# A change to a kernel

A Trainium2 kernel in Tile. Each change is traced through the code before it is run; then its result is given, and at the end why.

## The reference

~~~python
import jax, jax.numpy as jnp
from jax import lax
import numpy as np
D_MODEL = 1024
BATCH = 1
SEQ = 1024
DEPTH = 1
N_MIXERS = 2
D_FF = 4 * D_MODEL
EPS = 1e-6
GLA_HEADS = 4
GLA_DK = D_MODEL // 2
GLA_DV = D_MODEL
GLA_HEAD_K = GLA_DK // GLA_HEADS
GLA_HEAD_V = GLA_DV // GLA_HEADS
GLA_GATE_RANK = 16
GLA_GATE_NORM = 16.0
GLA_CHUNK = 64
GLA_IN = 2 * GLA_DK + 2 * GLA_DV + GLA_GATE_RANK
FOX_HEADS = 16
FOX_HEAD_DIM = D_MODEL // FOX_HEADS
FOX_BLOCK = 128
FOX_IN = 3 * D_MODEL + FOX_HEADS + D_MODEL
kernel_name = "gla_fox_interleaved_hybrid"
def rms_norm(x, g):
    xf = x.astype(jnp.float32)
    y = xf * lax.rsqrt(jnp.mean(xf * xf, axis=-1, keepdims=True) + EPS)
    return (y * g.astype(jnp.float32)).astype(x.dtype)
def sqrelu_mlp(h, w1, w2):
    return jnp.square(jax.nn.relu(h @ w1)) @ w2
def gla_mixer(h, w_in, w_gk_up, b_gk, g_onorm, w_out):
    B, S, _ = h.shape
    C = GLA_CHUNK
    N = S // C
    proj = h @ w_in
    q, k, v, r, gk_low = jnp.split(
        proj, [GLA_DK, 2 * GLA_DK, 2 * GLA_DK + GLA_DV, 2 * GLA_DK + 2 * GLA_DV], axis=-1)
    log_a = jax.nn.log_sigmoid((gk_low @ w_gk_up + b_gk).astype(jnp.float32)) / GLA_GATE_NORM
    def to_chunks(t, dh):
        return t.astype(jnp.float32).reshape(B, N, C, GLA_HEADS, dh).transpose(1, 0, 3, 2, 4)
    qc = to_chunks(q, GLA_HEAD_K) * (GLA_HEAD_K ** -0.5)
    kc = to_chunks(k, GLA_HEAD_K)
    vc = to_chunks(v, GLA_HEAD_V)
    gc = to_chunks(log_a, GLA_HEAD_K)
    causal = jnp.tril(jnp.ones((C, C), dtype=bool))
    def step(state, inp):
        qb, kb, vb, gb = inp
        b = jnp.cumsum(gb, axis=-2)
        o_inter = jnp.einsum('bhck,bhkv->bhcv', qb * jnp.exp(b), state)
        diff = b[:, :, :, None, :] - b[:, :, None, :, :]
        decay = jnp.exp(jnp.where(causal[:, :, None], diff, -jnp.inf))
        attn = jnp.einsum('bhik,bhjk,bhijk->bhij', qb, kb, decay)
        o_intra = jnp.einsum('bhij,bhjv->bhiv', attn, vb)
        b_last = b[:, :, -1:, :]
        k_dec = kb * jnp.exp(b_last - b)
        state = state * jnp.exp(b_last[:, :, 0, :])[..., None] + jnp.einsum('bhck,bhcv->bhkv', k_dec, vb)
        return state, o_inter + o_intra
    state0 = jnp.zeros((B, GLA_HEADS, GLA_HEAD_K, GLA_HEAD_V), jnp.float32)
    _, o = lax.scan(step, state0, (qc, kc, vc, gc))
    o = o.transpose(1, 0, 3, 2, 4).reshape(B, S, GLA_HEADS, GLA_HEAD_V).astype(h.dtype)
    o = rms_norm(o, g_onorm).reshape(B, S, GLA_DV)
    return (o * jax.nn.silu(r)) @ w_out
def fox_mixer(h, w_in, b_f, g_q, g_k, w_out):
    B, S, _ = h.shape
    H, Dh = FOX_HEADS, FOX_HEAD_DIM
    nb = S // FOX_BLOCK
    proj = h @ w_in
    q, k, v, f_logit, o_gate = jnp.split(
        proj, [D_MODEL, 2 * D_MODEL, 3 * D_MODEL, 3 * D_MODEL + H], axis=-1)
    q = rms_norm(q.reshape(B, S, H, Dh), g_q).transpose(0, 2, 1, 3)
    k = rms_norm(k.reshape(B, S, H, Dh), g_k).transpose(0, 2, 1, 3)
    v = v.reshape(B, S, H, Dh).transpose(0, 2, 1, 3)
    log_f = jax.nn.log_sigmoid((f_logit + b_f).astype(jnp.float32))
    c = jnp.cumsum(log_f, axis=1).transpose(0, 2, 1)
    scale = Dh ** -0.5
    key_pos = jnp.arange(S)
    q_blocks = q.reshape(B, H, nb, FOX_BLOCK, Dh).transpose(2, 0, 1, 3, 4)
    c_blocks = c.reshape(B, H, nb, FOX_BLOCK).transpose(2, 0, 1, 3)
    def attend(args):
        qb, cq, blk = args
        s = jnp.einsum('bhqd,bhkd->bhqk', qb, k).astype(jnp.float32) * scale
        s = s + cq[..., None] - c[:, :, None, :]
        q_pos = blk * FOX_BLOCK + jnp.arange(FOX_BLOCK)
        s = jnp.where(key_pos[None, :] <= q_pos[:, None], s, -jnp.inf)
        p = jax.nn.softmax(s, axis=-1)
        return jnp.einsum('bhqk,bhkd->bhqd', p.astype(v.dtype), v)
    o = lax.map(attend, (q_blocks, c_blocks, jnp.arange(nb)))
    o = o.transpose(1, 0, 3, 2, 4).reshape(B, S, D_MODEL)
    return (o * jax.nn.sigmoid(o_gate)) @ w_out
def setup_inputs(seed: int = 0) -> dict:
    key = jax.random.key(seed)
    ks = jax.random.split(key, 24)
    f32 = jnp.float32
    nrm = lambda k, shape, fan_in: jax.random.normal(k, shape, f32) * (fan_in ** -0.5)
    gain = lambda k, n: 1.0 + 0.05 * jax.random.normal(k, (n,), f32)
    return {
        "x": jax.random.normal(ks[0], (BATCH, SEQ, D_MODEL), f32),
        "l0_norm_mix": gain(ks[1], D_MODEL),
        "l0_w_in": nrm(ks[2], (D_MODEL, GLA_IN), D_MODEL),
        "l0_w_gk_up": nrm(ks[3], (GLA_GATE_RANK, GLA_DK), GLA_GATE_RANK),
        "l0_b_gk": 0.1 * jax.random.normal(ks[4], (GLA_DK,), f32),
        "l0_g_onorm": gain(ks[5], GLA_HEAD_V),
        "l0_w_out": nrm(ks[6], (GLA_DV, D_MODEL), GLA_DV),
        "l0_norm_ffn": gain(ks[7], D_MODEL),
        "l0_w_ff1": nrm(ks[8], (D_MODEL, D_FF), D_MODEL),
        "l0_w_ff2": nrm(ks[9], (D_FF, D_MODEL), D_FF),
        "l1_norm_mix": gain(ks[10], D_MODEL),
        "l1_w_in": nrm(ks[11], (D_MODEL, FOX_IN), D_MODEL),
        "l1_b_f": jax.random.uniform(ks[12], (FOX_HEADS,), f32, 1.0, 5.0),
        "l1_g_q": gain(ks[13], FOX_HEAD_DIM),
        "l1_g_k": gain(ks[14], FOX_HEAD_DIM),
        "l1_w_out": nrm(ks[15], (D_MODEL, D_MODEL), D_MODEL),
        "l1_norm_ffn": gain(ks[16], D_MODEL),
        "l1_w_ff1": nrm(ks[17], (D_MODEL, D_FF), D_MODEL),
        "l1_w_ff2": nrm(ks[18], (D_FF, D_MODEL), D_FF),
        "final_norm": gain(ks[19], D_MODEL),
    }
def reference(x, l0_norm_mix, l0_w_in, l0_w_gk_up, l0_b_gk, l0_g_onorm, l0_w_out,
              l0_norm_ffn, l0_w_ff1, l0_w_ff2,
              l1_norm_mix, l1_w_in, l1_b_f, l1_g_q, l1_g_k, l1_w_out,
              l1_norm_ffn, l1_w_ff1, l1_w_ff2, final_norm):
    layers = (
        (l0_norm_mix, (l0_w_in, l0_w_gk_up, l0_b_gk, l0_g_onorm, l0_w_out), l0_norm_ffn, l0_w_ff1, l0_w_ff2),
        (l1_norm_mix, (l1_w_in, l1_b_f, l1_g_q, l1_g_k, l1_w_out), l1_norm_ffn, l1_w_ff1, l1_w_ff2),
    )
    mixers = (gla_mixer, fox_mixer)
    for i in range(DEPTH):
        norm_mix, mix_params, norm_ffn, w1, w2 = layers[i]
        x = x + mixers[i % N_MIXERS](rms_norm(x, norm_mix), *mix_params)
        x = x + sqrelu_mlp(rms_norm(x, norm_ffn), w1, w2)
    return rms_norm(x, final_norm)
_drawn_inputs = setup_inputs
def setup_inputs(seed=0):
    import zlib
    import numpy as np
    out = dict(_drawn_inputs(seed))
    spreads = {}
    factors = {}
    for name, (base, spread) in spreads.items():
        noise = np.random.default_rng([zlib.crc32(name.encode()), seed]).standard_normal(out[name].shape)
        drawn = base * np.exp(spread * noise) if base else spread * noise
        out[name] = __import__('jax').numpy.asarray(drawn.astype(out[name].dtype))
    for name, factor in factors.items():
        out[name] = (out[name] * factor).astype(out[name].dtype)
    return out
~~~

## The kernel

This version passes the check below. Parts that the changes do not touch are left out, as marked.

~~~python
from contextlib import ExitStack
import concourse.bass as bass
import concourse.tile as tile
from concourse import mybir
from concourse._compat import with_exitstack
from concourse.masks import make_identity
F32 = mybir.dt.float32
F32R = mybir.dt.float32r
BF16 = mybir.dt.bfloat16
U16 = mybir.dt.uint16
I32 = mybir.dt.int32
AF = mybir.ActivationFunctionType
ALU = mybir.AluOpType
P = 128
T = 1024
D = 1024
KT = D // P
TT = T // P
H = 4
DV = 256
# ... lines 21 to 34 left out
def hybrid_trunk(ctx: ExitStack, tc: tile.TileContext, x, xT, w_head, w_r, w_gk, w_up,
# ... lines 36 to 39 left out
    dram = ctx.enter_context(tc.tile_pool(name="dram", bufs=1, space=bass.MemoryType.DRAM))
# ... lines 41 to 44 left out
    def new(tag, dtype=F32):
        count[0] += 1
        pool_ = ps if tag in ("mm", "gl") else sb
        return pool_.tile(SHAPE.get(tag, [P, 1024]), dtype, tag=tag, bufs=BUFS[tag], name=f"{tag}{count[0]}")
    def f32(ap):
        return ap.bitcast(F32)
    def mm(o, w, m, start, stop, partial=False):
        pe.matmul(o, w, m, start=start, stop=stop, skip_group_check=partial)
    def mm3(o, whi, wlo, mhi, mlo, start, stop, partial=False):
        mm(o, whi, mhi, start, False, partial)
        mm(o, whi, mlo, False, False, partial)
        mm(o, wlo, mhi, False, stop, partial)
    last = {}
    def split(hi, lo, src):
        last["split"] = act.activation(hi, src, AF.Copy)
        last["low"] = dve.tensor_tensor(lo, src, f32(hi), op=ALU.subtract)
# ... lines 61 to 67 left out
    one, eps, nb_gk = vec[:, 22:23], vec[:, 23:24], vec[:, 24:28]
# ... lines 69 to 76 left out
    top = sb.tile([P, 8 * H], F32, name="top")
    def rstd_of(y, ss, n, cnt):
        m, t = new("st")[:, 0:n], new("st")[:, 0:n]
        act.activation(y, ss, AF.Ln, scale=1.0 / cnt, bias=eps)
        act.activation(y, y, AF.Exp, scale=-0.5)
        dve.tensor_scalar(m, ss, -0.5 / cnt, -0.5 * EPS, op0=ALU.mult, op1=ALU.add)
        if n == 1:
            dve.scalar_tensor_tensor(t, y, y, m, op0=ALU.mult, op1=ALU.mult)
        else:
            dve.tensor_tensor(t, y, y, op=ALU.mult)
            dve.tensor_tensor(t, t, m, op=ALU.mult)
        dve.scalar_tensor_tensor(y, t, 1.5, y, op0=ALU.add, op1=ALU.mult)
    def bc(ap, shape):
        return ap.to_broadcast(shape)
    def run(general):
        stat = {n: sb.tile([P, w], F32, tag=n, bufs=1, name=f"{n}{int(general)}")
                for n, w in dict(ss1=8, rstd1=8, ss2=8, rstd2=8, rstd3=8, tok=32, est=96).items()}
        ss1, rstd1, ss2, rstd2, rstd3 = (stat[n] for n in ("ss1", "rstd1", "ss2", "rstd2", "rstd3"))
        r_sq, r_qs, r_neg, r_ss = (stat["tok"][:, 8 * n:8 * n + 8] for n in range(4))
        e_in, e_out, e_mid = (stat["est"][:, 32 * n:32 * n + 32].rearrange("p (h c) -> p h c", c=TT) for n in range(3))
        def half(hf):
# ... lines 98 to 106 stand in the diff
                return f
            if s_form:
                return (("11", ()), ("t", (("t", "21", ADD, "22"),)), ("t", (("t", "t", SUB, "11"), ("21", "11", SUB, "21"))),
                        ("t", (("t", "12", SUB, "t"),)), ("21", ()), ("12", ()), ("22", ()))
            return (("11", ()), ("t", (("t", "12", SUB, "11"),)), ("t", (("t", "22", SUB, "t"), ("12", "22", SUB, "12"))),
                    ("22", ()), ("12", ()), ("21", ()), ("t", (("t", "21", SUB, "t"),)))
        def kl(tile_):
            return tile_.rearrange("p (k l t) -> p k l t", k=2, l=2)
        class Side:
            def __init__(self, s_form, blocks, eng, temp, made=None, late=False):
                self.s_form, self.form, self.blocks, self.eng, self.temp, self.made = (
                    s_form, form(s_form, late), blocks, eng, temp, made)
                self.first, self.late = lambda n, kh: None, late
            def ap(self, name, kp, n):
                if name == "t" and "t" not in self.blocks:
                    self.blocks["t"] = self.temp()
                return self.blocks[name](kp, n)
            def sums(self, n):
                for kp in (0, 2):
# ... lines 126 to 132 stand in the diff
                out = []
                for kh in range(2):
                    if not self.form[n][1]:
                        self.first(n, kh)
                    v = kl(new("big", F32R))
                    split(v[:, :, 0, :], v[:, :, 1, :], self.ap(self.form[n][0], 2 * kh, 2))
                    out.append(v)
                if self.made:
                    self.made(n, out)
                return out
        def in_tile(tile_):
            v = tile_.rearrange("p (k t) -> p k t", t=512)
            return lambda kp, n: v[:, kp:kp + n, :]
        def in_pair(units):
            vs = [u.rearrange("p (k t) -> p k t", t=512) for u in units]
            return lambda kp, n: vs[kp // 2][:, kp % 2:kp % 2 + n, :]
        W_TAGS = {True: {"11": "wa", "21": "wa", "22": "wb", "12": "wb"},
                  False: {"11": "wb", "12": "wa", "22": "wa", "21": "wb"}}
        def weight_side(s_form, src, eng, first_tag=None, late=False):
            side = Side(s_form, {}, eng, lambda: in_pair([new("wa"), new("wa")]), late=late)
            def load(name):
                tag = first_tag if first_tag and name == "11" else W_TAGS[s_form][name]
                units = [new(tag), new(tag)]
                side.blocks[name] = in_pair(units)
                for kh in range(2):
                    src(int(name[0]) - 1, int(name[1]) - 1, kh, units[kh])
            side.load = load
            return side
# ... lines 161 to 163 left out
        def step(n, lhs, rhs, sink, by_lane=False, between={}, fine=False):
# ... lines 165 to 174 left out
            if by_lane:
                for lane in range(4):
                    for kp in range(4):
                        product(lane, kp)
                        for f in between.get((lane, kp), ()):
                            f()
            elif fine:
                for kp in range(4):
                    for lane in range(4):
                        product(lane, kp)
            else:
                for kh in range(2):
                    for lane in range(4):
                        product(lane, 2 * kh)
                        product(lane, 2 * kh + 1)
        def chunks_of(plan, ops, hooks, sinks, last_by_lane=False, turns={}):
            def operand(i, at):
                which, order = plan[i][2], plan[i][4]
                w, x_ = plan[i][which], plan[i][1 - which]
                made = {}
                for turn in turns.get((i, at), ("W", "n", "x", "X") if which == 0 else ("x", "X", "W", "n")):
                    if callable(turn):
                        turn()
                    elif turn == "x":
                        x_.sums(order[at])
                    elif turn == "X":
                        made[1 - which] = x_.split(order[at])
                    elif turn == "w":
# ... lines 203 to 209 stand in the diff
                if i < len(plan):
                    w = plan[i][plan[i][2]]
                    for name in names[w.s_form]:
                        w.load(name)
            if not ops:
                ops.append(operand(0, 0))
            for i, (_, _, _, sink, order) in enumerate(plan):
                for at, n in enumerate(order):
                    for f in hooks.get((i, at), ()):
                        f()
                    cur = ops.pop(0)
                    if at == 5:
# ... lines 222 to 228 stand in the diff
                        f()
                    here = {k[2:]: v for k, v in hooks.items() if len(k) == 4 and k[:2] == (i, at)}
                    final_step = last_by_lane and (i, at) == (len(plan) - 1, 6)
                    step(n, *cur, sinks.get((i, at), sink), bool(here) or final_step, here, (i, at) in fine_steps)
        fine_steps = set()
        def from_qk(a, b, kh, dst):
            kt = 4 * b + 2 * kh
            d3 = dst.rearrange("p (k f) -> p k f", k=2)
            nc.sync.dma_start(d3[:, :, 0:P], w_head[0, kt // 2].rearrange("p (k n) -> p k n", k=2)[:, :, a * P:a * P + P])
            for k in range(2):
                nc.sync.dma_start(d3[:, k, P:].rearrange("p (h c) -> p h c", c=P),
                                  w_head[1:H, a][:, :, (kt + k) * P:(kt + k + 1) * P].rearrange("h p c -> p h c"))
        def from_v(a, b, kh, dst):
            kt = 4 * b + 2 * kh
            d3 = dst.rearrange("p (k f) -> p k f", k=2)
            for i in range(2):
                h = 2 * a + i
                if h == 0:
                    s3 = w_head[0, kt // 2].rearrange("p (k n) -> p k n", k=2)[:, :, 256:512]
                else:
                    s3 = w_head[h, 2 + b][:, 2 * kh * DV:(2 * kh + 2) * DV].rearrange("p (k n) -> p k n", k=2)
                nc.sync.dma_start(d3[:, :, i * DV:i * DV + DV], s3)
# ... lines 251 to 258 stand in the diff
        xq = Side(False, {}, dve, pair_temp, made=lambda n, tiles: n not in (0, 5) and keep(n, tiles), late=True)
        def scaled(raw, kt):
            return act.activation(raw, raw, AF.Copy, scale=g_mix[:, kt:kt + 1])
        def scaled_split(hi, lo, raw, kt, on_act=True):
            g = g_mix[:, kt:kt + 1]
            if on_act:
                act.activation(hi, raw, AF.Copy, scale=g)
            else:
                dve.tensor_scalar(hi, raw, g, None, op0=ALU.mult)
            dve.scalar_tensor_tensor(lo, raw, g, f32(hi), op0=ALU.mult, op1=ALU.subtract)
        def load_x(name):
            i, j = int(name[0]) - 1, int(name[1]) - 1
            units = [new("vx"), new("vx")]
            xq.blocks[name] = in_pair(units)
            for kh in range(2):
                nc.sync.dma_start(units[kh].rearrange("p (k t) -> p k t", k=2), x_piece(4 * i + 2 * kh, 2, j))
        def scale_x(kh, *names):
            for name in names:
                for kp in (2 * kh, 2 * kh + 1):
                    raw, kt = xq.blocks[name](kp, 1)[:, 0, :], 4 * (int(name[0]) - 1) + kp
                    if name == "11":
                        op = dve.tensor_scalar(raw, raw, g_mix[:, kt:kt + 1], None, op0=ALU.mult)
                    else:
                        op = scaled(raw, kt)
                    if name != "21":
                        order_after(tc, op, last[{"11": "low", "12": "split", "22": "sums"}[name]], wait=False)
        def first():
# ... lines 286 to 288 left out
            with tc.high_priority():
                for kt in range(4):
                    kh, k = kt // 2, kt % 2
                    xr, wr = xq.blocks["11"](kt, 1)[:, 0, :], wqk.blocks["11"](kt, 1)[:, 0, :]
# ... lines 293 to 297 left out
                for kt in range(4):
                    kh, k = kt // 2, kt % 2
                    xr, wr = xq.blocks["11"](kt, 1)[:, 0, :], wqk.blocks["11"](kt, 1)[:, 0, :]
# ... lines 301 to 307 left out
        ops_a = [first()]
# ... lines 309 to 324 left out
        def split_up():
            order_after(tc, act.activation(wus, wur, AF.Copy), last["split"], wait=False)
# ... lines 327 to 329 left out
        box = {}
# ... lines 331 to 336 left out
        def token_rms(ts):
            for t in ts:
                xr = new("g4")
                nc.sync.dma_start(xr, x[t * P:(t + 1) * P, :])
                order_after(tc, act.activation(xr, xr, AF.Square, accum_out=ss1[:, t:t + 1]), last["split"], wait=False)
# ... lines 342 to 348 left out
        def qk_view(a, h):
            if (a, h // 2) not in qk:
                qk[a, h // 2] = new("hq")
            return qk[a, h // 2][:, (h % 2) * T:(h % 2) * T + T]
        def qk_into(n, lane, p_):
            d = qk_view(int(PART[n][0]) - 1, lane)[:, half(int(PART[n][1]) - 1)]
            with tc.high_priority():
                if n in (3, 4, 5):
                    op = dve.tensor_tensor(d, p_, d, op=ALU.add)
                    if n == 5 and lane:
                        order_after(tc, op, last["s1" if lane == 1 else "s1_low"], wait=False)
                else:
                    op = act.activation(d, p_, AF.Copy)
                    if n == 0:
                        order_after(tc, op, last["split"], wait=False)
        v = {}
        def v_into(n, lane, p_):
            a, e = int(PART[n][0]) - 1, int(PART[n][1]) - 1
            t = 4 * e + lane
            if t not in v:
                v[t] = new("vx")
            d, r = v[t][:, half(a)], r_sq[:, t:t + 1]
            with tc.high_priority():
                if n in (3, 4, 5):
                    dve.scalar_tensor_tensor(d, p_, r, d, op0=ALU.mult, op1=ALU.add)
                else:
# ... lines 375 to 392 stand in the diff
            u = new("g4")
            dg, rbc = u[:, 0:512], u[:, 512:1024]
            pb = new("mm")
            for c in range(4):
                cs = slice(c * P, c * P + P)
                dve.tensor_scalar(dg[:, cs], ident, rstd1[:, hf * 4 + c:hf * 4 + c + 1], None, op0=ALU.mult)
                mm(pb[:, cs], ones, dg[:, cs], True, True)
            act.activation(rbc, pb, AF.Copy)
            if hf == 0:
                box["gk"] = new("g4", F32R)
            raw, gk = box["raw"][hf], box["gk"][:, half(hf)]
            dst = raw if hf == 0 else dg
            dve.tensor_tensor(dst, raw, rbc, op=ALU.mult)
            act.activation(gk, dst, AF.Copy)
            dve.tensor_tensor(gk[64:128, :], dst[64:128, :], f32(gk[64:128, :]), op=ALU.subtract)
        def chunks(ap):
            return ap.rearrange("p (c t) -> p c t", t=P)
        def gate_in(h, hf, bank_tag):
            zp = new(bank_tag)
            mm(zp, wus[:, h * P:(h + 1) * P], box["gk"][:, half(hf)], True, True)
            u = new("g4")
            l, r = u[:, 0:512], u[:, 512:1024]
            act.activation(l, zp, AF.Abs, bias=b_gk[:, h:h + 1])
            act.activation(r, zp, AF.Relu, scale=-1.0, bias=nb_gk[:, h:h + 1])
            box["u", h, hf] = l, r
        def gate(h, hf):
            l, r = box.pop(("u", h, hf))
            order_after(tc, act.activation(l, l, AF.Exp, scale=-1.0), last["split"], wait=False)
# ... lines 421 to 425 left out
        def prep_fast(h, hf):
            a_, w = gate(h, hf)
            a, c4 = chunks(a_), slice(4 * hf, 4 * hf + 4)
            qh, kh = (qk_view(n, h)[:, half(hf)] for n in range(2))
            act.activation(e_in[:, h, c4].unsqueeze(2), a[:, :, MID:MID + 1], AF.Exp, scale=-GN)
            pool.tensor_copy(top[:, 8 * h + 4 * hf:8 * h + 4 * hf + 4].unsqueeze(2), a[:, :, P - 1:P])
            dve.tensor_tensor(chunks(w), a, bc(a[:, :, MID:MID + 1], [P, 4, P]), op=ALU.subtract)
            act.activation(a_, w, AF.Exp, scale=GN)
            act.activation(w, w, AF.Exp, scale=-GN)
            pool.tensor_copy(e_out[:, h, c4].unsqueeze(2), chunks(w)[:, :, P - 1:P])
            dve.tensor_tensor(qh, w, qh, op=ALU.mult)
            dve.tensor_tensor(kh, a_, kh, op=ALU.mult)
        at_general = {}
        def prep_general(h, hf):
# ... lines 440 to 444 left out
            at = at_general[hf, h // 2][:, half(h % 2)]
# ... lines 446 to 482 left out
        ops_c = {}
        def operands(c, bank_tag="gl"):
            ah, kd = (new("wa", F32R) for _ in range(2))
            hs, ls = slice(0, 512), slice(512, 1024)
            if general:
                for pair in range(2):
                    src = at_general[c // 4, pair].rearrange("p (h c t) -> p h c t", h=2, c=4)[:, :, c % 4, :]
                    split(two(ah[:, hs], pair), two(ah[:, ls], pair), src)
            else:
                dp = new(bank_tag)
                for h in range(H):
                    kc, qc = (qk_view(n, h)[:, c * P:c * P + P] for n in (1, 0))
                    mm(dp[:, h * P:(h + 1) * P], kc, qc, True, True)
                at = new("at")
                dve.tensor_tensor(chunks(at), chunks(dp), bc(cmask, [P, 4, P]), op=ALU.mult)
                split(ah[:, hs], ah[:, ls], at)
            kp = new(bank_tag)
            for h in range(H):
                pe.transpose(kp[:, h * P:(h + 1) * P], qk_view(1, h)[:, c * P:c * P + P], ident)
            split(kd[:, hs], kd[:, ls], kp)
            ops_c[c] = ah, kd
        def v_split(c):
            vh = [new("wb", F32R) for _ in range(2)]
            for pair in range(2):
                split(vh[pair][:, 0:512], vh[pair][:, 512:1024], v[c][:, half(pair)])
# ... lines 508 to 514 stand in the diff
            for h in range(H):
                mm3(s_[h // 2][:, (h % 2) * DV:(h % 2) * DV + DV], *hl_of(kd, h, P), *hl_of(v[c][h // 2], h % 2, DV), True, True)
            if not general:
                pool.tensor_tensor(e_mid[:, :, c:c + 1], e_out[:, :, c:c + 1], e_in[:, :, c + 1:c + 2], op=ALU.mult)
            if c == 0:
                state["Z"] = new("g4")
            Z = state["Z"]
            S = new("g4")
            with tc.high_priority():
                for pair in range(2):
                    zs = half(pair)
                    if c == 0:
                        dve.tensor_copy(Z[:, zs], s_[pair])
                    for h in (2 * pair, 2 * pair + 1):
                        vs = slice(h * DV, h * DV + DV)
                        if c:
                            g = e_out[:, h, c:c + 1] if general else e_mid[:, h, c - 1:c]
# ... lines 532 to 539 stand in the diff
            on, st = new("g4"), new("st")
            ss, y, m, t2 = (st[:, 4 * n:4 * n + 4] for n in range(4))
            o = [new("gl") for _ in range(2)]
            for h in range(H):
                d = o[h // 2][:, (h % 2) * DV:(h % 2) * DV + DV]
# ... lines 545 to 551 stand in the diff
                    act.activation(on[:, vs], o[h // 2][:, (h % 2) * DV:(h % 2) * DV + DV], AF.Square, accum_out=ss[:, h:h + 1])
                act.activation(y, ss, AF.Ln, scale=r_ss[:, c:c + 1], bias=eps)
                act.activation(y, y, AF.Exp, scale=-0.5)
                dve.tensor_scalar(m, ss, r_ss[:, c:c + 1], EPS, op0=ALU.mult, op1=ALU.add)
                dve.tensor_tensor(t2, y, y, op=ALU.mult)
                dve.scalar_tensor_tensor(t2, t2, -0.5, m, op0=ALU.mult, op1=ALU.mult)
                dve.scalar_tensor_tensor(y, t2, 1.5, y, op0=ALU.add, op1=ALU.mult)
                for h in range(H):
# ... lines 560 to 611 stand in the diff
        xq_split = xq.split
        xq.first = lambda n, kh: scale_x(kh, *{5: ("21",), 1: ("11", "12"), 2: ("22",)}.get(n, ()))
        def remember(n):
            xlive[n] = xq_split(n)
# ... lines 616 to 622 stand in the diff
        def gk_first_out():
            u, pg = new("g4"), box["raw"][0]
            box["raw"] = [u[:, 0:512]]
            act.activation(u[:, 0:512], pg, AF.Copy)
        def x12_load():
            box["x12"] = [new("raw"), new("g4")]
            for kh in range(2):
                nc.sync.dma_start(box["x12"][kh].rearrange("p (k t) -> p k t", k=2), x_piece(2 * kh, 2, 1))
        def x12_split():
            for kh in range(2):
                raw, hi, lo = box["x12"][kh], new("g4", F32R), new("g4" if kh else "raw", F32R)
# ... lines 634 to 652 stand in the diff
            hooks.update({(1, 0, 2, 3): (g(gate_in, 0, 0, "mm"), g(gate_in, 1, 0, "mm")),
                          (1, 0, 3, 3): (g(gate_in, 2, 0, "mm"),),
                          (1, 1, 0, 1): (g(gate_in, 3, 0, "mm"), g(prep_fast, 0, 0)),
# ... lines 656 to 684 stand in the diff
                dve.tensor_reduce(over[:, 0:1], top, axis=mybir.AxisListType.X, op=ALU.max)
                dve.tensor_scalar(over[:, 1:2], over[:, 0:1], RANGE, None, op0=ALU.is_gt)
                pf = new("gl")
                mm(pf[:, 0:1], ones, over[:, 1:2], True, True)
                dve.tensor_copy(flag, pf[:, 0:1])
            if general:
                if c % 4 == 0:
                    for h in range(H):
                        prep_general(h, c // 4)
# ... lines 694 to 717 stand in the diff
        def from_up(c):
            def bring(a, b, kh, dst):
                for k in range(2):
                    k0 = (4 * b + 2 * kh + k) * P
                    nc.sync.dma_start(dst[:, k * 512:k * 512 + 512].rearrange("p (f j) -> p f j", j=P),
                                      w_ff1[8 * c + 4 * a:8 * c + 4 * a + 4, :, k0:k0 + P].rearrange("f p j -> p f j"))
            return bring
        def from_down(c):
            def bring(a, b, kh, dst):
                f0 = 8 * c + 4 * a + 2 * kh
                nc.sync.dma_start(dst.rearrange("p (k n) -> p k n", k=2),
                                  w_ff2[f0:f0 + 2, :, half(b)].rearrange("k p n -> p k n"))
# ... lines 730 to 734 left out
        def onto_x1(n, lane, p_):
            e, dh = int(PART[n][0]) - 1, int(PART[n][1]) - 1
            xd = x1[4 * e + lane][:, half(dh)]
            with tc.high_priority():
                return dve.tensor_tensor(xd, p_, xd, op=ALU.add)
# ... lines 740 to 760 left out
        def transposed(hf, kts):
            for kt in kts:
# ... lines 763 to 765 left out
                p_ = new("mm")
# ... lines 767 to 794 left out
        class Stored:
            s_form = False
            def sums(self, n):
                pass
            def split(self, n):
                out = []
                for kh in range(2):
                    w = new("big", F32R)
                    nc.sync.dma_start(w.bitcast(F32), xw[n][kh])
                    out.append(kl(w))
                return out
# ... lines 806 to 841 left out
        def norm_after(last, e):
            def then(n, lane, p_):
# ... lines 844 to 850 left out
        hooks = {(0, 5, 3, 1): (0, (0, 1)), (0, 5, 3, 3): (0, (2, 3)), (0, 6, 0, 3): (0, (4, 5)), (0, 6, 1, 3): (0, (6, 7)),
                 (1, 0, 2, 3): (1, (0, 1)), (1, 0, 3, 1): (1, (2, 3)), (1, 0, 3, 3): (1, (4, 5)), (1, 1, 0, 1): (1, (6, 7))}
        hooks = {k: (g(transposed, *w),) for k, w in hooks.items()}
        hooks[0, 0, 3, 3] = (g(outputs_T, TT - 1, "mm"),)
# ... lines 855 to 872 left out
def lay_out(inputs):
# ... lines 874 to 878 left out
    wq, wk, wv, wr, wg = (w_in[:, a:b] for a, b in ((0, 512), (512, 1024), (1024, 2048), (2048, 3072), (3072, 3088)))
# ... lines 880 to 888 left out
    w_r = wr.reshape(KT, P, 8, P).transpose(2, 1, 0, 3).reshape(8, P, 1024)
# ... lines 890 to 912 left out
~~~

## The check

Each version is built for the chip and then run in the instruction-level simulator with its race detector on. The run must end, and the outputs must be finite and agree with the reference within bounds. A version can fail by a data race, a semaphore race, a deadlock, NaN or inf, wrong values, a read of memory that it has not written, or a refusal by the build. The simulator fills memory that was never written with NaN and refuses most reads of bytes that still belong to an earlier tile. Tile gives a tile its slot at its first write; tiles of one tag take their slots in the order in which the code first writes them, while other ready work may be reordered; a deadlock over slots is found when the kernel is built. The race detector takes semaphore waits and drains, with what follows from them, as order. Queue order serves between TensorE's matmuls and transposes, except in the row-tile case below; on another engine it does not order a compute instruction's write after an earlier compute instruction's read, whatever the distance. It also counts as data races, when nothing orders them, two engines on one PSUM bank and 32-partition quadrant, reads included; two matmuls from different row tiles of one tiling mode into one bank and quadrant; and two Pool instructions in which different Q7 cores both read or both write the same 16 partitions, the cores being counted from each operand's start partition. A wait on an engine's compute instruction covers its earlier compute instructions. Most reads of SBUF or PSUM bytes last written under another tensor's name are refused, padding included.

## Change 1, to the kernel above

~~~diff
--- before.py
+++ after.py
@@ -98,9 +98,14 @@
             return slice(hf * 512, hf * 512 + 512)
         BANK = "UVUVUWU"
         USUAL, PLAIN = (0, 1, 2, 3, 4, 5, 6), (0, 5, 1, 2, 3, 4, 6)
+        R_FIRST, R_LAST = (0, 5, 2, 4, 6), (1, 3)
         PART = ("11", "22", "12", "12", "22", "11", "21")
         ADD, SUB = ALU.add, ALU.subtract
         def form(s_form, late):
+            if late == "r":
+                return {0: ("11", ()), 5: ("12", ()), 4: ("21", ()), 6: ("22", ()), 1: ("t", ()),
+                        2: ("11", (("t", "21", ADD, "22"), ("21", "11", SUB, "21"), ("11", "t", SUB, "11"))),
+                        3: ("12", (("12", "12", SUB, "11"),))}
             if late:
                 f = [list(e) for e in form(s_form, False)]
                 f[4][1], f[2][1] = f[2][1][1:], f[2][1][:1]
@@ -126,7 +131,7 @@
                     self.first(n, kp // 2)
                     for o, x_, op, y_ in self.form[n][1]:
                         op = self.eng.tensor_tensor(*(self.ap(b, kp, 2) for b in (o, x_, y_)), op=op)
-                        if n == 4 and self.late:
+                        if n == 4 and self.late is True:
                             order_after(tc, op, last["low"], wait=False)
                         last["sum"] = op
             def split(self, n):
@@ -203,7 +208,7 @@
                         w.sums(order[at])
                     elif turn == "W":
                         made[which] = w.split(order[at])
-                    elif at < 6:
+                    elif at + 1 < len(order):
                         w.sums(order[at + 1])
                 return made[0], made[1]
             def load(i, names):
@@ -222,7 +227,7 @@
                         load(i + 1, {True: ("11", "12"), False: ("11", "12", "22")})
                     if at == 6:
                         load(i + 1, {True: ("21", "22"), False: ("21",)})
-                    nxt = (i, at + 1) if at < 6 else (i + 1, 0)
+                    nxt = (i, at + 1) if at + 1 < len(order) else (i + 1, 0)
                     if nxt[0] < len(plan):
                         ops.append(operand(*nxt))
                     for f in hooks.get((i, at, "then"), ()):
@@ -251,8 +256,7 @@
         def x_piece(kt, n, hf):
             return xT[kt * P:(kt + n) * P, half(hf)].rearrange("(k p) t -> p k t", p=P)
         wqk = weight_side(True, from_qk, dve, late=True)
-        xv = [[dram.tile([P, 2048], F32, name=f"xv{n}{kh}{int(general)}") for kh in range(2)] for n in range(8)]
-        X12 = 7
+        xv = [[dram.tile([P, 2048], F32, name=f"xv{n}{kh}{int(general)}") for kh in range(2)] for n in range(7)]
         def keep(n, tiles):
             for kh in range(2):
                 nc.sync.dma_start(xv[n][kh], tiles[kh].rearrange("p k l t -> p (k l t)").bitcast(F32))
@@ -375,18 +379,18 @@
                     box["v"] = act.activation(d, p_, AF.Copy, scale=r)
         class KeptX:
             s_form = False
-            def __init__(self):
-                self.tiles = {}
+            def __init__(self, again=()):
+                self.tiles, self.again = {}, again
             def sums(self, n):
                 pass
             def split(self, n):
                 out = self.tiles[n] = [kl(new("big", F32R)) for _ in range(2)]
                 for kh in range(2):
-                    if n in (0, 5):
+                    if n in self.again:
                         split(out[kh][:, :, 0, :], out[kh][:, :, 1, :], xq.blocks["21" if n else "11"](2 * kh, 2))
                     else:
                         nc.sync.dma_start(out[kh].rearrange("p k l t -> p (k l t)").bitcast(F32), xv[n][kh])
-                if n in (0, 5):
+                if n in self.again:
                     keep(n, out)
                 return out
         def spread_rms(hf):
@@ -508,7 +512,7 @@
             v[c] = vh
         def hl_of(tile_, h, w):
             return [tile_[:, l * 512 + h * w:l * 512 + h * w + w] for l in range(2)]
-        state = {}
+        state, normed_o = {}, {}
         def new_state(c):
             kd = ops_c[c][1]
             s_ = [new("gl") for _ in range(2)]
@@ -532,8 +536,8 @@
                             dve.scalar_tensor_tensor(Z[:, vs], Z[:, vs], g, s_[pair][:, (h % 2) * DV:(h % 2) * DV + DV],
                                                      op0=ALU.mult, op1=ALU.add)
                         g = one if general else e_mid[:, h, c:c + 1]
-                        dve.tensor_scalar(S[:, vs], Z[:, vs], g, None, op0=ALU.mult)
-            state["next"] = S
+                        pool.tensor_scalar(S[:, vs], Z[:, vs], g, None, op0=ALU.mult)
+            state["S"] = S
         def outputs(c):
             ah = ops_c[c][0]
             S = state.get("S")
@@ -545,7 +549,6 @@
                 mm3(d, *hl_of(ah, h, P), *hl_of(v[c][h // 2], h % 2, DV), True, c == 0)
                 if c:
                     mm(d, qk_view(0, h)[:, c * P:c * P + P], S[:, h * DV:h * DV + DV], False, True)
-            state["S"] = state.get("next")
             with tc.high_priority():
                 for h in range(H):
                     vs = slice(h * DV, h * DV + DV)
@@ -560,52 +563,66 @@
                     vs = slice(h * DV, h * DV + DV)
                     dve.scalar_tensor_tensor(on[:, vs], o[h // 2][:, (h % 2) * DV:(h % 2) * DV + DV], y[:, h:h + 1],
                                              rr[c][:, vs], op0=ALU.mult, op1=ALU.mult)
-            ops_c[c] = on
+            normed_o[c] = on
         def outputs_T(c, bank_tag):
-            on = ops_c.pop(c)
+            on = normed_o.pop(c)
             for j in range(2):
                 tp = new(bank_tag)
                 for h in range(H):
                     pe.transpose(tp[:, h * P:(h + 1) * P], on[:, h * DV + j * P:h * DV + j * P + P], ident)
                 for pair in range(2):
                     act.activation(pair_cols(j, pair, c), two(tp, pair), AF.Copy, scale=g_on[:, j:j + 1])
-        wr, wraw, rr, xt_, rbank = {}, {}, {}, {}, {}
-        PLAIN_AT = {(0, 0): 0, (1, 0): 5, (1, 1): 3, (0, 1): X12}
-        def load_wr(a, kq, tag):
-            raw = new(tag)
+        rr, rbank, xt_, wr, stage = {}, {}, {}, {}, {}
+        rw = [dram.tile([P, T], F32, name=f"rw{t}{int(general)}") for t in range(TT)]
+        def silu(t, d, z, tmp):
+            act.activation(tmp, z, AF.Exp, scale=r_neg[:, t:t + 1])
+            act.activation(tmp, tmp, AF.Ln, bias=one)
+            act.activation(tmp, tmp, AF.Exp, scale=-1.0)
+            dve.scalar_tensor_tensor(d, z, r_qs[:, t:t + 1], tmp, op0=ALU.mult, op1=ALU.mult)
+        def r_into(n, lane, p_):
+            a, e = int(PART[n][0]) - 1, int(PART[n][1]) - 1
+            t = 4 * e + lane
+            if n != 5 and lane % 2 == 0:
+                stage[n, lane // 2] = new("raw" if n in (0, 4) else "g4")
+            d = stage[0 if n == 5 else n, lane // 2][:, half(lane % 2)]
+            if n in (0, 2, 4):
+                with tc.high_priority():
+                    act.activation(d, p_, AF.Copy)
+            elif n == 5:
+                with tc.high_priority():
+                    dve.tensor_tensor(d, p_, d, op=ALU.add)
+                silu(t, d, d, p_)
+            else:
+                silu(t, d, p_, d)
+            if n:
+                nc.sync.dma_start(rw[t][:, half(a)], d)
+        def from_r(a, b, kh, dst):
             for k in range(2):
-                nc.sync.dma_start(raw[:, half(k)].rearrange("p (f c) -> p f c", c=P),
-                                  w_r[4 * a:4 * a + 4, :, (2 * kq + k) * P:(2 * kq + k + 1) * P].rearrange("f p c -> p f c"))
-            wraw[a, kq] = raw
-        def split_wr(a, kq):
-            raw = wraw.pop((a, kq))
-            w = kl(new("big", F32R))
-            split(w[:, :, 0, :], w[:, :, 1, :], raw.rearrange("p (k f) -> p k f", k=2))
-            wr[a, kq] = w
-        def load_xt(t, i):
+                k0 = (4 * b + 2 * kh + k) * P
+                nc.sync.dma_start(dst[:, half(k)].rearrange("p (f c) -> p f c", c=P),
+                                  w_r[4 * a:4 * a + 4, :, k0:k0 + P].rearrange("f p c -> p f c"))
+        def load_xt(t, n):
             u = new("wb", F32R)
             u3 = u.rearrange("p (k c) -> p k c", c=P)
             for kh in range(2):
-                src = xv[PLAIN_AT[i, t // 4]][kh].rearrange("p (k t) -> p k t", t=512)
+                src = xv[n][kh].rearrange("p (k t) -> p k t", t=512)
                 nc.sync.dma_start(u3[:, 4 * kh:4 * kh + 4, :].bitcast(F32), src[:, :, (t % 4) * P:(t % 4) * P + P])
-            xt_[t, i] = u3
+            xt_[t, n] = u3
+        def load_r(t):
+            rr[t] = new("big")
+            nc.sync.dma_start(rr[t][:, 0:T], rw[t])
         def r_part(t, n):
-            a, i = (((0, 0), (1, 0), (1, 1), (0, 1)) if t else ((0, 0), (0, 1), (1, 0), (1, 1)))[n]
-            if i == 0:
-                rbank[a] = new("mm")
-            u = xt_[t, i]
-            for k in range(4):
-                kt = 4 * i + k
-                w = wr[a, kt // 2][:, kt % 2]
-                mm3(rbank[a], u[:, 2 * k, :], u[:, 2 * k + 1, :], w[:, 0, :], w[:, 1, :], kt == 0, kt == 7)
-            if i == 1:
-                if t not in rr:
-                    rr[t] = new("raw")
-                s, p_ = rr[t][:, half(a)], rbank[a]
-                act.activation(s, p_, AF.Exp, scale=r_neg[:, t:t + 1])
-                act.activation(s, s, AF.Ln, bias=one)
-                act.activation(s, s, AF.Exp, scale=-1.0)
-                dve.scalar_tensor_tensor(s, p_, r_qs[:, t:t + 1], s, op0=ALU.mult, op1=ALU.mult)
+            if n == R_LAST[0]:
+                rbank[t] = new("mm")
+            u, p_ = xt_.pop((t, n)), rbank[t]
+            for kp in range(4):
+                w = wr[n][kp // 2][:, kp % 2]
+                mm3(p_, u[:, 2 * kp, :], u[:, 2 * kp + 1, :], w[:, 0, :], w[:, 1, :], n == R_LAST[0] and kp == 0,
+                    n == R_LAST[1] and kp == 3, True)
+            d = rr[t][:, half(int(PART[n][0]) - 1)]
+            with tc.high_priority():
+                dve.tensor_tensor(d, p_, d, op=ALU.add)
+            silu(t, d, d, rr[t][:, T:T + 512])
         def g(f, *args):
             return lambda: f(*args)
         xlive = {}
@@ -616,7 +633,7 @@
             return xlive[n]
         xq.split = remember
         xlive[0] = ops_a[0][1]
-        xk = KeptX()
+        xk, xr_ = KeptX((0, 5)), KeptX()
         def gk_first():
             pg = gk_rows(new("mm"), range(KT), lambda kt, hl: xlive[0 if kt < 4 else 5][kt % 4 // 2][:, kt % 2, hl, :], True, True)
             box["raw"] = [pg]
@@ -634,19 +651,24 @@
                 for k in range(2):
                     scaled_split(hi[:, half(k)], lo[:, half(k)], raw[:, half(k)], 2 * kh + k)
                 box["x12"][kh] = hi, lo
-                d = xv[X12][kh].rearrange("p (k l t) -> p k l t", k=2, l=2)
-                for hl in range(2):
-                    nc.sync.dma_start(d[:, :, hl, :], f32(box["x12"][kh][hl]).rearrange("p (k t) -> p k t", k=2))
         def gk_second(part):
             if part == 0:
                 box["raw"].append(gk_rows(new("mm"), range(4, KT), lambda kt, hl: xk.tiles[3][kt % 4 // 2][:, kt % 2, hl, :], True, False))
             else:
                 gk_rows(box["raw"][1], range(4), lambda kt, hl: box["x12"][kt // 2][hl][:, half(kt % 2)], False, True)
         wv = weight_side(True, from_v, dve, late=True)
+        wR = weight_side(True, from_r, pool, late="r")
+        def r_last():
+            for n in R_LAST:
+                wr[n] = wR.split(n)
+                load_xt(4, n)
+            load_r(0)
+            load_r(4)
         fine_steps.add((0, 0))
         hooks = {(0, 1): (gk_first,), (0, 1, "then"): (gk_first_out,), (0, 3): (split_up,),
                  (0, 4): (g(token_rms, range(0, 4)),), (0, 5): (g(token_rms, range(4, 8)),),
                  (1, 0, 0, 3): (g(spread_rms, 0),),
+                 (2, 4): (r_last,),
                  (1, 2): (x12_load,), (1, 4): (x12_split,), (1, 5): (g(gk_second, 0),),
                  (1, 5, 1, 3): (g(gk_second, 1),), (1, 5, 2, 3): (g(spread_rms, 1),)}
         if not general:
@@ -656,29 +678,19 @@
                           (1, 2): (x12_load,),
                           (1, 2, "then"): (g(prep_fast, 1, 0),), (1, 3, "then"): (g(prep_fast, 2, 0),),
                           (1, 4): (), (1, 4, "then"): (g(prep_fast, 3, 0), x12_split),
-                          (1, 5): (g(gk_second, 0),) + tuple(g(load_wr, 0, kq, "wa") for kq in range(4)),
-                          (1, 6): tuple(g(f, a, kq, *tag) for f, a, kq, tag in
-                                        [(split_wr, 0, kq, ()) for kq in range(4)]
-                                        + [(load_wr, 1, kq, ("wa" if kq > 1 else "raw",)) for kq in range(4)]),
+                          (1, 5): (g(gk_second, 0),),
                           (1, 6, 2, 1): (g(gate_in, 0, 1, "mm"), g(prep_fast, 0, 1)),
-                          (1, 6, 3, 1): (g(operands, 0, "mm"),)})
-        chunks_of([(wqk, xq, 0, qk_into, PLAIN), (xk, wv, 1, v_into, PLAIN)], ops_a, hooks, {},
+                          (2, 0, 0, 1): (g(gate_in, 1, 1, "mm"), g(prep_fast, 1, 1)),
+                          (2, 0, 2, 1): (g(gate_in, 2, 1, "mm"),), (2, 0, 3, 1): (g(gate_in, 3, 1, "mm"),),
+                          (2, 1, "then"): (g(prep_fast, 2, 1),), (2, 2, "then"): (g(prep_fast, 3, 1),),
+                          (2, 4, 2, 1): (g(operands, 0, "mm"),)})
+        chunks_of([(wqk, xq, 0, qk_into, PLAIN), (xk, wv, 1, v_into, PLAIN), (xr_, wR, 1, r_into, R_FIRST)], ops_a, hooks, {},
                   turns={(0, 1): ("X", split_gate, "W"), (0, 2): ("x", "X", "w", "W", lambda: last.update(sums=last["split"], s1=last["sum"], s1_low=last["low"]), "n"),
-                         (0, 3): ("W", "x", "X", "n")})
+                         (0, 3): ("W", "x", "X", "n"), (2, 3): ("x", "X", "W", g(wR.sums, 3))})
         last_v = box["v"]
-        if general:
-            for a in range(2):
-                for kq in range(4):
-                    load_wr(a, kq, "wa")
-                    split_wr(a, kq)
-        load_xt(0, 0)
-        load_xt(0, 1)
-        if not general:
-            for kq in range(4):
-                split_wr(1, kq)
         v_split(0)
-        for n in range(4):
-            r_part(0, n)
+        R_PARTS = [(t, n) for t in range(4, TT) for n in R_LAST]
+        r_part(*R_PARTS[0])
         for c in range(TT):
             if c == 4 and not general:
                 over = new("st")
@@ -694,24 +706,22 @@
                 operands(c)
             more = c + 1 < TT
             if more:
-                load_xt(c + 1, 0)
-                load_xt(c + 1, 1)
-                new_state(c)
-                r_part(c + 1, 0)
+                if c + 2 < TT:
+                    load_xt(*R_PARTS[c + 2])
+                if c + 1 < 4:
+                    load_r(c + 1)
+                if R_PARTS[c + 1][1] == R_LAST[0]:
+                    load_r(R_PARTS[c + 1][0])
+                v_split(c + 1)
+                if not general:
+                    operands(c + 1, "mm")
             outputs(c)
             if more:
-                v_split(c + 1)
-                r_part(c + 1, 1)
-                if not general:
-                    if c + 1 < H:
-                        gate_in(c + 1, 1, "gl")
-                        prep_fast(c + 1, 1)
-                    operands(c + 1)
-                r_part(c + 1, 2)
+                new_state(c)
             if c:
                 outputs_T(c - 1, "gl")
             if more:
-                r_part(c + 1, 3)
+                r_part(*R_PARTS[c + 1])
         def from_out(a, b, kh, dst):
             nc.sync.dma_start(dst.rearrange("p (h n) -> p h n", h=2),
                               w_out[4 * b + 2 * a:4 * b + 2 * a + 2, :, half(kh)].rearrange("h p n -> p h n"))
~~~

### Trace

**Step 1. The hunks, in order.**
- `R_FIRST, R_LAST` and the `late == "r"` form are new: a dict keyed by product number, with three sums under 2 and one under 3.
- `self.late is True` keeps the ordering edge off the new side.
- The "n" turn and `nxt` follow `len(order)` instead of 6.
- `xv` shrinks from 8 to 7 DRAM pairs, and `X12` goes.
- `KeptX` takes `again`.
- `new_state` scales S on Pool and stores `state["S"]`. `outputs` no longer advances it and files `on` in `normed_o`.
- The r projection becomes a seven-product plan: `r_into`, `from_r`, DRAM tiles `rw`, `load_r` (tag "big"), `load_xt` by product, and `r_part` for products 1 and 3 only.
- Hook `(2, 4): (r_last,)` and gate hooks under `(2, ...)` are new.
- The chunk loop issues loads, splits, operands, outputs and the state in a new order.

**Step 2. Is the algebra of the "r" form right?** The entries read (out, x, op, y). Product 2 gives t = 21+22, then 21 = 11−21, then 11 = t−11. These are S1, S3 and S2 of the s form printed below it. Product 3 gives 12 = 12−S2 = S4. Product 1 takes t, product 4 takes "21", and 0, 5 and 6 take the raw blocks. The pairing with the x side agrees, and no sign is wrong.

**Step 3. Are blocks overwritten before they are split?** For plan 2 `which` is 1, so the default turn is ("x","X","W","n").
- Operand (2,0) splits 11; its "n" calls sums(5), which is empty.
- Operand (2,1) splits 12; "n" calls sums(2), which overwrites 21 and 11 after 11 was split.
- Operand (2,2) splits the new 11 (S2).
- Operand (2,3) has its own turn: W splits 21 (S3), then `g(wR.sums, 3)` overwrites 12, which was split two operands before.
- Operand (2,4) splits 22, and `at + 1 < len(order)` is 5 < 5, false.

Later `r_last` splits t and then 12. Each block is consumed before its overwrite.

**Step 4. Do the x products exist in DRAM?** `xq` keeps every product but 0 and 5. `xk = KeptX((0, 5))` keeps those two during plan 1. Plan 2 reads 0, 5, 2, 4 and 6, and `load_xt` reads 1 and 3. All seven are written earlier in program order.

**Step 5. What does `r_into` write, and when?** It stores `rw[t][:, half(a)]` for nonzero n, with (a, e) from `PART[n]` and t = 4e+lane:
- at 0, n = 0: "11", stage only, no store;
- at 1, n = 5: "11", tiles 0–3, columns 0–511;
- at 2, n = 2: "12", tiles 4–7, columns 0–511;
- at 3, n = 4: "22", tiles 4–7, columns 512–1023;
- at 4, n = 6: "21", tiles 0–3, columns 512–1023.

So `rw[0]` is complete only after the step at index 4, and `rw[4]` after the step at index 3.

**Step 6. When does `load_r` read them?** `load_r` issues `nc.sync.dma_start(rr[t][:, 0:T], rw[t])`, all 1024 columns. `r_last` ends with `load_r(0)` and `load_r(4)` and hangs on hook `(2, 4)`.

In `chunks_of` the body for an index begins `for f in hooks.get((i, at), ()): f()`, then `cur = ops.pop(0)`, and ends with `step(n, *cur, sinks.get((i, at), sink), ...)`. The hook at (2,4) therefore runs before the step for n = 6. At that point `rw[4]` has both halves, while `rw[0]` has columns 0–511 only.

Could another line fill `rw[0][:, 512:1024]` first? The only writer of `rw` is `nc.sync.dma_start(rw[t][:, half(a)], d)`, and only n = 6 gives a = 1 with e = 0. Could the non-general update move the hook? It sets `(2, 4, 2, 1)`, a different key. Could dependency tracking delay the load behind the later store? The store comes later in program order, so the pair is a write after a read: the store waits for the load. The load thus sees 512 unwritten columns on every schedule.

**Step 7. Is the bad half consumed?** `outputs(0)` uses `rr[c][:, vs]` for h = 0..3, so heads 2 and 3 read columns 512–1023. For t = 0 no `r_part` touches `rr[0]`; `R_PARTS` holds only t of 4 to 7. Nothing rewrites those columns after the load. NaN reaches `on` and, through `outputs_T`, the output projection for tokens 0–127. The other loads are sound: `load_r(1)` to `load_r(3)` run in the chunk loop, after plan 2.

**Step 8. The last two products.** V is the sum of products 1 and 3. `r_part(4, 1)` starts the bank and adds to half 1 ("22"); `r_part(4, 3)` accumulates and adds to half 0 ("12"). U was stored raw for n = 2 and 4, so both totals are complete before `silu`. The bank is read between two matmuls of its group; the PSUM page of the Trainium skill allows a synchronised read of a partial sum.

**Step 9. Operand rules.** `silu` for n = 5 uses the PSUM tile as `tmp`, in fp32, and its last instruction has one PSUM tensor, `tmp`. For n = 6 the PSUM tensor is `z` alone. `pool.tensor_scalar(S, Z, g)` touches SBUF only, as do the Pool sums, and all start at partition 0, so each Q7 core keeps its own partitions.

**Step 10. State and slots.** `outputs(c)` runs before `new_state(c)`, so it reads S of chunk c−1; at c = 0 it skips S. The long-lived "big" tiles are 4 for `wr` and at most 4 for `rr` (3, 4, 5 and 6 at c = 3), 8 against the 8 of the former `wr`. In `r_last` the first `load_xt` follows the split of "22", and the second follows the split of "12". `BUFS` is left out, so the totals are not formed.

**Step 11. Weighing.** One certain fault stands: `load_r(0)` copies the second half of `rw[0]` before the step for n = 6 writes it. The bytes were never written, so the read itself is the first wrong event, and the NaN it carries into `outputs(0)` comes afterwards. A report of NaN is the nearest alternative. No build fault or race was found ahead of it. The forecast is a read of unwritten memory.

Verdict before the run: it reads memory that it has not written, or goes out of bounds (chance of passing: 4 in 100).

### Result

The version produced NaN or inf.

~~~text
NonfiniteError: rw00_194 has 65536 nan elements, 50%
~~~

## Trying a fix

Step 6 found this fault. `rw00` is `rw[0]` of the fast run, and 65536 NaN elements are half of 128 × 1024: columns 512–1023. The load must follow the step for product 6; `load_r(4)` may stay.

~~~diff
--- before.py
+++ after.py
@@ -663,5 +663,4 @@
                 wr[n] = wR.split(n)
                 load_xt(4, n)
-            load_r(0)
             load_r(4)
         fine_steps.add((0, 0))
@@ -689,4 +688,5 @@
                          (0, 3): ("W", "x", "X", "n"), (2, 3): ("x", "X", "W", g(wR.sums, 3))})
         last_v = box["v"]
+        load_r(0)
         v_split(0)
         R_PARTS = [(t, n) for t in range(4, TT) for n in R_LAST]
~~~

After `chunks_of` returns, all four stored steps precede `load_r(0)`, so the load reads both halves of `rw[0]` and still precedes `outputs(0)`. The order of "big" tiles changes only in that `rr[4]` now comes before `rr[0]`; the count does not grow, and the last step's operands are already used. The remaining risk is a race or wrong value in the later chunk loop that the NaN hid. The build got through its slots, which weighs for a pass. Chance of passing: 85 in 100.

The patched version passed the check.

The pass bears out that the early `load_r(0)` in `r_last` made the failure, and the check met no other fault once the load had moved. The patch cures the fault. The rest of the change stands, `load_r(4)` included. Either hunk alone was not tested, and the patched version was not run on a chip.

## Why change 1 failed

Tile makes a load wait only for stores that come earlier in program order; a later store waits for the load instead. In `chunks_of` a hook with a key such as `(2, 4)`, or one marked "then", runs before the `step(n, *cur, ...)` of its index, so it may load only what earlier steps stored; a hook with four numbers in its key is passed into the step itself. Before the change `rr[t]` was computed straight into an SBUF tile, with no DRAM stage to load too soon. A chip would be harmed too (not run): nothing in the code rewrites the half of `rr[0]`, so `outputs(0)` would use whatever DRAM held.

The trace in hindsight. Step 6 decided the case and holds, and step 5's table gives the same missing half. The forecast of step 11 named a read of unwritten memory where the message reports NaN, which that step kept as the nearest alternative. Step 7's path on into `on` and the output projection is not shown by the run, which stopped at the load's source. Step 10 formed no slot totals, since `BUFS` is left out. The patched version keeps the algebra, the Pool scaling and the state order of steps 2 to 10, which settles those doubts for the check only.

To carry over. When a result is staged through DRAM in parts and loaded whole from a hook, list which step stores each part and check whether the hook runs before or after that step. Tile orders a load only after stores that the code issued earlier.
